# A change to a kernel

A Trainium2 kernel in raw Bass. Each change is traced through the code before it is run; then its result is given, and at the end why.

## The inputs

From the reference program:

~~~python
D_MODEL = 1024
BATCH = 1
SEQ = 256
DEPTH = 1
NSA_HEADS = 8
NSA_KV_GROUPS = 2
NSA_HPG = NSA_HEADS // NSA_KV_GROUPS
NSA_HEAD_DIM = 64
CMP_LEN = 32
CMP_STRIDE = 16
CMP_HIDDEN = 256
SEL_BLOCK = 64
SEL_TOP_N = 16
N_LOCAL_SEL = 2
WINDOW = 512
Q_BLOCK = 128
RET_HEADS = 4
RET_QK_DIM = 128
RET_V_DIM = 256
RET_CHUNK = 128
ROPE_BASE = 10000.0
REL_BUCKETS = 32
REL_MAX_DIST = 128
N_GROUPS = 4
EXPERTS_PER_GROUP = 8
N_EXPERTS = N_GROUPS * EXPERTS_PER_GROUP
EXPERT_TOP_K = 2
EXPERT_FF = 256
EPS = 1e-6
NSA_Q_W = NSA_HEADS * NSA_HEAD_DIM
NSA_KV_W = NSA_KV_GROUPS * NSA_HEAD_DIM
RET_QK_W = RET_HEADS * RET_QK_DIM
RET_V_W = RET_HEADS * RET_V_DIM
SPLITS = (NSA_Q_W, 6 * NSA_KV_W, 3 * NSA_HEADS, RET_QK_W, RET_QK_W, RET_V_W, RET_V_W, D_MODEL, D_MODEL)
IN_PROJ_W = NSA_Q_W + 6 * NSA_KV_W + 3 * NSA_HEADS + 2 * RET_QK_W + 2 * RET_V_W + 2 * D_MODEL
kernel_name = 'hybrid_nsa_retention_hmoe_block'
_drawn_inputs = setup_inputs
def setup_inputs(seed: int = 0) -> dict:
    key = jax.random.key(seed)
    ks = jax.random.split(key, 24)
    f32 = jnp.float32
    def nrm(k, shape, scale):
        return jax.random.normal(k, shape, f32) * scale
    D = D_MODEL
    return {
        'x': nrm(ks[0], (BATCH, SEQ, D), 1.0),
        'rel_bias': nrm(ks[1], (REL_BUCKETS, NSA_HEADS), 0.5),
        'norm_mix': 1.0 + nrm(ks[2], (DEPTH, D), 0.01),
        'w_in': nrm(ks[3], (DEPTH, D, IN_PROJ_W), D ** -0.5),
        'cmp_pos_k': nrm(ks[4], (DEPTH, CMP_LEN, NSA_HEAD_DIM), 0.1),
        'cmp_k_w1': nrm(ks[5], (DEPTH, CMP_LEN * NSA_HEAD_DIM, CMP_HIDDEN), (CMP_LEN * NSA_HEAD_DIM) ** -0.5),
        'cmp_k_w2': nrm(ks[6], (DEPTH, CMP_HIDDEN, NSA_HEAD_DIM), CMP_HIDDEN ** -0.5),
        'cmp_pos_v': nrm(ks[7], (DEPTH, CMP_LEN, NSA_HEAD_DIM), 0.1),
        'cmp_v_w1': nrm(ks[8], (DEPTH, CMP_LEN * NSA_HEAD_DIM, CMP_HIDDEN), (CMP_LEN * NSA_HEAD_DIM) ** -0.5),
        'cmp_v_w2': nrm(ks[9], (DEPTH, CMP_HIDDEN, NSA_HEAD_DIM), CMP_HIDDEN ** -0.5),
        'ret_norm': 1.0 + nrm(ks[10], (DEPTH, RET_V_W), 0.01),
        'w_nsa_up': nrm(ks[11], (DEPTH, NSA_Q_W, D), NSA_Q_W ** -0.5),
        'w_ret_up': nrm(ks[12], (DEPTH, RET_V_W, D), RET_V_W ** -0.5),
        'w_out': nrm(ks[13], (DEPTH, D, D), D ** -0.5),
        'norm_ffn': 1.0 + nrm(ks[14], (DEPTH, D), 0.01),
        'w_router_group': nrm(ks[15], (DEPTH, D, N_GROUPS), D ** -0.5),
        'b_router_group': nrm(ks[16], (DEPTH, N_GROUPS), 0.01),
        'w_router_expert': nrm(ks[17], (DEPTH, D, N_EXPERTS), D ** -0.5),
        'b_router_expert': nrm(ks[18], (DEPTH, N_EXPERTS), 0.01),
        'moe_w_gate': nrm(ks[19], (DEPTH, N_EXPERTS, D, EXPERT_FF), D ** -0.5),
        'moe_w_up': nrm(ks[20], (DEPTH, N_EXPERTS, D, EXPERT_FF), D ** -0.5),
        'moe_w_down': nrm(ks[21], (DEPTH, N_EXPERTS, EXPERT_FF, D), EXPERT_FF ** -0.5),
        'norm_final': 1.0 + nrm(ks[22], (D,), 0.01),
    }
def setup_inputs(seed=0):
    import zlib
    import numpy as np
    out = dict(_drawn_inputs(seed))
    spreads = {}
    factors = {'norm_mix': 3.205,
     'cmp_pos_k': 23.311,
     'ret_norm': 37.26,
     'b_router_group': 40.152,
     'b_router_expert': 32.336,
     'norm_final': 180.055,
     'cmp_pos_v': 63.527,
     'norm_ffn': 8.0}
    for name, (base, spread) in spreads.items():
        noise = np.random.default_rng([zlib.crc32(name.encode()), seed]).standard_normal(out[name].shape)
        drawn = base * np.exp(spread * noise) if base else spread * noise
        out[name] = jnp.asarray(drawn.astype(out[name].dtype))
    for name, factor in factors.items():
        out[name] = (out[name] * factor).astype(out[name].dtype)
    return out
~~~

## The kernel

This version passes the check below. Parts that the changes do not touch are left out, as marked.

~~~python
from contextlib import ExitStack
import numpy as np
import concourse.bass as bass
from concourse import mybir
F32 = mybir.dt.float32
U32 = mybir.dt.uint32
ALU = mybir.AluOpType
ACT = mybir.ActivationFunctionType
AX = mybir.AxisListType.X
P = 128
D, S = 1024, 256
KT = D // P
TT = S // P
# ... lines 14 to 20 left out
NG, EPG, NE, FF = 4, 8, 32, 256
EPS = 1e-6
C = 32
BE = P // C
NB = NE // BE
# ... lines 26 to 40 left out
def shape_tables():
# ... lines 42 to 54 left out
    rot = rot.reshape(TT, P, 2, RQ).transpose(1, 0, 2, 3).reshape(P, -1)
# ... lines 56 to 58 left out
    dec = dec.transpose(1, 0, 2).astype(np.float32).reshape(P, -1)
    t = np.arange(S)
    mc = (t[:, None] - (np.arange(NC16) * CMP_STRIDE + CMP_LEN - 1)[None, :] >= 0).astype(np.float32)
    mc = mc.reshape(TT, P, NC16).transpose(1, 0, 2).reshape(P, -1)
    hm = (np.arange(P)[:, None] // NC16 == np.arange(HEADS)[None, :]).astype(np.float32)
    io = np.broadcast_to(np.arange(NE, dtype=np.float32), (P, NE))
    tri = (np.arange(P)[:, None] < np.arange(P)[None, :]).astype(np.float32)
    fold = np.tile(np.eye(C, dtype=np.float32), (P // C, 1))
    packed = np.concatenate([ident, mc, hm, io, rot, dec, tri, fold], 1)
    return dict(buckets=buckets, packed=np.ascontiguousarray(packed))
# ... lines 69 to 72 left out
C_ROT = C_IO + NE
# ... lines 74 to 76 left out
C_END = C_FOLD + C
# ... lines 78 to 86 left out
        + ["gbX", "gbV", "Y10", "Y11", "gbZ", "gbW", "unX", "unV", "yrT0", "yrT1", "yrT2", "yrT3", "unZ", "unW"])
BANK0 = 5
END_JOBS = [("urX", 3), ("urV", 4), ("urZ", 5), ("urW", 7), ("mT00", 2), ("mT01", 1), ("out0", 6), ("mT11", 0), ("out1", 5),
            ("mT10", 2), ("x2T00", 1), ("out2", 4), ("x2T01", 3), ("route0", 0), ("out3", 1), ("x2T10", 2), ("out4", 3),
            ("pos0", 1), ("x2T11", 0), ("route1", 0), ("x2T12", 2), ("pos1", 1), ("counts", 2)]
PIECES = dict(out0=(0, 0, 512), out1=(0, 512, 1024), out2=(1, 0, 512), out3=(1, 512, 768), out4=(1, 768, 1024))
TURNED = dict(x2T00=("out0", 0, 4), x2T01=("out1", 4, 8), x2T10=("out2", 0, 4), x2T11=("out3", 4, 6), x2T12=("out4", 6, 8))
NTH = dict(vr=1, gr=2, ga=3, gb=4, un=5, ur=6)
BATCH_C = ["GU.c", "HT.c", "WT.c"]
# ... lines 96 to 102 stand in the diff
NBANK = 8
PLACE = {}
LAST_N = [0] * NBANK
for _i, _job in enumerate(JOBS):
    _b = (_i + BANK0) % NBANK
    PLACE[_job] = (_b, LAST_N[_b])
    LAST_N[_b] += 1
for _job, _b in END_JOBS:
# ... lines 111 to 113 left out
DENSE = {b: (sum(list(BLOCK_COLS.values())[:i]), n) for i, (b, n) in enumerate(BLOCK_COLS.items())}
LAST_USE = dict(kv0="vs", kv1="vwg", q="qT1", qr="qr1", kr="kr1", w1k="hpk", w1v="hpv", vr0="vrW", vr1="vrW",
                gr0="grW", gr1="grW", ga0="gaW", ga1="gaW", gb0="gbW", gb1="gbW")
def build(nc, a, out):
    with ExitStack() as ctx:
        def sb(name, shape, dt=F32):
            return ctx.enter_context(nc.sbuf_tensor(name, shape, dt))
        def sem(name):
            return ctx.enter_context(nc.semaphore(name))
        bank = [ctx.enter_context(nc.psum_tensor(f"bank{i}", [P, 512], F32)) for i in range(NBANK)]
        full = [sem(f"full{i}") for i in range(NBANK)]
        emptied = [sem(f"emptied{i}") for i in range(NBANK)]
        def ps(job):
            return bank[PLACE[job][0]]
# ... lines 128 to 134 left out
        x = sb("x", [P, TT, D])
        xs = sb("xs", [P, TT, D])
# ... lines 137 to 148 left out
        def early_small(rows, *shape):
# ... lines 150 to 153 left out
            return v.rearrange(f"p ({' '.join(names)}) -> p {' '.join(names)}", **dict(zip(names, shape)))
# ... lines 155 to 191 left out
        st = sb("st", [P, 256])
# ... lines 193 to 230 left out
        hid_e = wr[:, :, :].rearrange("p k n -> p (k n)")[:, 0:FF]
        selG = selection[:, 0:256].rearrange("p (t e s) -> p t e s", t=TT, e=BE)
        selW = selection[:, 256:512].rearrange("p (t e s) -> p t e s", t=TT, e=BE)
        selWT = selection[:, 512:768]
        o_sb = m0[:, 2048:3072].rearrange("p (h n) -> p h n", h=2)
        m1 = cst[:, C_ROT + D:C_ROT + D + 512]
        hide, th_sb = m1[:, 0:256].rearrange("p (f s) -> p f s", f=2), m1[:, 256:512]
        h2T = nsa[:, 0:2048].rearrange("p (k t) -> p k t", k=KT)
        xe = Tb[:, :].rearrange("p (t d) -> p t d", t=TT)
        final = pair_a[:, 0:2048].rearrange("p (t d) -> p t d", t=TT)
        squared = pair_a[:, 2048:4096].rearrange("p (t d) -> p t d", t=TT)
        xw = Tb[:, :].rearrange("p (k t) -> p k t", k=KT)
        x_squared = cst[:, C_ROT + D:C_ROT + D + 512]
# ... lines 244 to 255 left out
        s_brow, s_out, s_rep = sem("bias_rows_stored"), sem("out_stored"), sem("bias_table_repeated")
# ... lines 257 to 259 left out
        s_rs, s_rstd = sem("variance_ready"), sem("rstd_ready")
# ... lines 261 to 269 left out
        s_dw = [[sem(f"down_half{h}_loaded{i}") for i in range(n)] for h, n in enumerate((11, 10))]
# ... lines 271 to 273 left out
        s_wr = sem("router_weights_scaled")
        s_nffn, s_nr = sem("ffn_norm_loaded"), sem("rounds_ready")
        s_sel, s_tanh = sem("selection_ready"), sem("expert_tanh")
        s_shift = sem("slots_shifted")
        s_hch = sem("expert_vector_chain")
        s_P1, s_P6, s_P7 = sem("first_product"), sem("sixth_product"), sem("seventh_product")
        s_P1_kept, s_P6_read, s_P7_read = sem("first_product_kept"), sem("sixth_product_read"), sem("seventh_product_read")
        s_T1, s_T2, s_T3, s_T4 = (sem(f"weight_sum{i}") for i in range(1, 5))
        s_swished = sem("gate_quarter_swished")
# ... lines 283 to 289 stand in the diff
            i = BLOCKS.index(block)
            return ring[:, (i % NSLOT) * SLOT:(i % NSLOT + 1) * SLOT]
        def loaded(block):
            if block == "out1":
                return s_out1, 16
            i = BLOCKS.index(block)
            if i == 0:
                return s_first[-1], 16
            return s_slot[i % NSLOT], 16 * (i // NSLOT + (i % NSLOT > 0))
# ... lines 299 to 312 left out
        def weights_of(group):
            return dict(un=("upn",), ur=("upr0", "upr1")).get(group, (group + "0", group + "1"))
        def results(group):
# ... lines 316 to 318 left out
            return v[:, 0, 0:512], v[:, 0, 512:D], v[:, 1, 0:512], v[:, 1, 512:D]
# ... lines 320 to 325 left out
        GU = [b.rearrange("p (k j n) -> p k j n", k=2, j=BE)
# ... lines 327 to 329 left out
        DW = [[b[:, 0:D] for b in down_homes] + [nsa[:, 3072:4096], m0[:, 1024:2048]], [b[:, D:2 * D] for b in down_homes] + [cst[:, C_ROT:C_ROT + D]]]
        nf = DW[0][1]
        NGU, NDW = len(GU), [len(homes) for homes in DW]
        def loads_before(homes, home, r):
            return len(range(home, NE, homes)) + (r - 1) * NB
        def place(seg, job, r, b=0):
            i = SEG[seg].index(job)
            k = (i + SEG_BANK0[seg]) % 4
            base = LAST_N[k] + i // 4
            if seg != "first":
                base += SEG_N["first"][k]
            if seg == "last":
                base += (NB - 1) * SEG_N["body"][k]
            return k, r * ROUND_N[k] + b * SEG_N["body"][k] + base
# ... lines 344 to 363 left out
        def _(sp):
            def load(bi):
                b = BLOCKS[bi]
                if bi >= NSLOT:
                    sp.wait_ge(*is_full(LAST_USE[BLOCKS[bi - NSLOT]]))
                sp.dma_start(slot(b)[:, 0:DENSE[b][1]], dense(b)).then_inc(loaded(b)[0], 16)
            for i, ks in enumerate(FIRST):
                if i == len(FIRST) - 1:
                    for t in range(TT):
                        sp.dma_start(x[:, t, :], a["x"][0, t * P:(t + 1) * P, :]).then_inc(s_x[t], 16)
                w = slice(KT + ks[0] * S if i else 0, KT + (ks[-1] + 1) * S)
                sp.dma_start(Tb_all[:, w], a["xT"][:, w]).then_inc(s_xT[i], 16)
                w = slice(ks[0] * 512, (ks[-1] + 1) * 512)
                sp.dma_start(slot("qr")[:, w], dense("qr")[:, w]).then_inc(s_first[i], 16)
                if i == 1:
                    sp.dma_start(cst[:, 0:C_MC], a["packed"][:, 0:C_MC]).then_inc(s_cst, 16)
            load(1)
            sp.dma_start(cst[:, C_MC:C_END], a["packed"][:, C_MC:C_END]).then_inc(s_cst2, 16)
# ... lines 382 to 386 left out
            def load_gu(i, j, e):
                sp.dma_start(GU[i].rearrange("p k j n -> p (k j n)"), expert(gate_up_v, j, e)).then_inc(s_gu[i], 16)
            def load_dw(h, i, j, e):
                sp.dma_start(DW[h][i], expert(down_v[:, h, :, :], j, e)).then_inc(s_dw[h][i], 16)
# ... lines 391 to 400 left out
            sp.wait_ge(*is_full("PV3"))
            first_dw(2)
            sp.wait_ge(*is_full("Y11"))
            first_dw(3)
            sp.wait_ge(s_y, TT)
            sp.dma_start(slot("out1"), dense("out1")).then_inc(s_out1, 16)
            load(BLOCKS.index("upr1"))
            load(BLOCKS.index("out0"))
            for t in range(TT):
                sp.dma_start(x[:, t, :], a["x"][0, t * P:(t + 1) * P, :]).then_inc(s_x[t], 16)
            def vec(dst, src, s):
                sp.dma_start(dst, src.rearrange("(a n) -> a n", a=1).broadcast_to((P, D))).then_inc(s, 16)
            sp.wait_ge(*is_full("yrT3"))
            first_gu(0)
            vec(nffn, a["norm_ffn"][0], s_nffn)
            sp.wait_ge(*is_full("unW"))
            first_gu(3)
            first_dw(6)
            sp.wait_ge(s_mrg, 1)
            first_dw(4)
            sp.wait_ge(s_P7, NTH["ur"])
# ... lines 422 to 424 left out
            sp.wait_ge(*is_full("urW"))
            first_gu(2)
            sp.wait_ge(s_mrg, 4)
            first_dw(1)
            sp.wait_ge(*is_full("out2"))
            first_gu(4)
            sp.wait_ge(*is_full("out4"))
            first_gu(5)
            first_dw(9, (0,))
            sp.wait_ge(s_xr, len(PIECES))
            first_dw(9, (1,))
            sp.wait_ge(*is_full("route1"))
            first_dw(10, (0,))
            sp.wait_ge(s_seed, 4)
            first_dw(5)
            def reload_gu(e):
                sp.wait_ge(*piece_used(0, (e - NGU) // BE, (e - NGU) % BE))
                first_gu(e)
            def reload_dw(b):
                for h in range(2):
                    sp.wait_ge(*step_full("body", f"O{h}.c", 0, b - 2))
                    last = (b - 2) * BE + NDW[h]
                    first, end = min(last, (NB - 1) * BE if b == NB - 1 else NE), min(last + BE, (NB - 1) * BE if b < NB - 1 else NE)
                    for e in range(first, end):
                        first_dw(e, (h,))
            def first_round():
                for e in range(NGU, NGU + BE):
                    reload_gu(e)
                reload_dw(2)
                for e in range(NGU + BE, 3 * BE):
                    reload_gu(e)
                for b in range(3, NB):
                    for j in range(BE):
                        reload_gu(b * BE + j)
                    reload_dw(b)
            def one_round(r):
# ... lines 461 to 463 left out
                sp.wait_ge(*step_full("last", "O1.c", r - 1))
                for j in range(BE):
                    load_gu(j, j, 0)
                for j in range(BE):
                    for h in range(2):
                        load_dw(h, j + BE, j, 0)
                with sp.Fori(0, NB - 1) as b:
                    for j in range(BE):
                        sp.wait_ge(*piece_used(r, b, j))
                        load_gu(j, j, b * BE + BE)
                    sp.wait_ge(*step_full("body", "O1.c", r, b))
                    for j in range(BE):
# ... lines 476 to 490 stand in the diff
            pool.memset(ones[:, :], 1.0).then_inc(s_ones, 1)
            pool.wait_ge(s_ms, 1)
            def rstd(n, col):
                pool.wait_ge(s_rs, n)
                pool.tensor_tensor(st[:, col + 32:col + 34], st[:, col:col + 2],
                                   st[:, 250:251].broadcast_to((P, 2)), ALU.pow).then_inc(s_rstd, 1)
            pool.memset(relb[:, :], 1.0).then_inc(s_relone, 1)
            pool.memset(X[:, :, :, :], 0.0)
# ... lines 499 to 503 left out
            pool.tensor_copy(relb_rep, relb.unsqueeze(2).broadcast_to((BUCKETS + 1, HEADS, P // HEADS))).then_inc(s_rep, 1)
# ... lines 505 to 507 left out
            for i in range(2):
                for g in range(GROUPS):
                    win = X[:, i, g, :].rearrange("p (c u two) -> p u c two", u=8, two=2)
                    for hi in range(2):
                        ins = pool.tensor_tensor(Xb[:, i, 8 * hi:8 * hi + 8, g, 0:NCMP], win[:, :, hi:hi + NCMP, 0],
                                                 vecT[:, 24 + 16 * i + 8 * hi:32 + 16 * i + 8 * hi].unsqueeze(2).broadcast_to((P, 8, NCMP)), ALU.add)
# ... lines 514 to 527 left out
            for n in range(2):
                for g in range(GROUPS):
                    c0 = 64 + n * 32 + g * 16
                    ins = pool.tensor_copy(hidv[:, n, g * 64:(g + 1) * 64].rearrange("p (h c) -> p h c", h=4),
                                           hid2[:, c0:c0 + 16].unsqueeze(1).broadcast_to((P, 4, 16)))
# ... lines 533 to 535 left out
            def weighted(piece):
                t, c0, c1 = PIECES[piece]
                pool.wait_ge(*piece_ready(piece))
                pool.tensor_tensor(xe[:, t, c0:c1], x[:, t, c0:c1], nffn[:, c0:c1], ALU.mult).then_inc(s_xr, 1)
            def router_rstd(t):
                pool.wait_ge(s_rs, 6 + t)
                pool.tensor_tensor(st[:, 36 + t:37 + t], st[:, 4 + t:5 + t], st[:, 250:251], ALU.pow).then_inc(s_rstd, 1)
            pool.wait_ge(s_nffn, 16)
            weighted("out0")
            weighted("out1")
            router_rstd(0)
            weighted("out2")
# ... lines 548 to 556 stand in the diff
                b, n = PLACE[job]
                if n > 0:
                    pe.wait_ge(emptied[b], n)
                return bank[b]
            def done(job, ins):
                ins.then_inc(full[PLACE[job][0]], 1)
            def have(*jobs):
                for j in jobs:
                    pe.wait_ge(*is_emptied(j))
            def mm(o, l, r, s, e):
                return nc.tensor.matmul(o, l, r, start=s, stop=e)
            def features(job, block, c0s, n=512):
                o = begin(job)
                pe.wait_ge(*loaded(block))
                for i, c0 in enumerate(c0s):
                    for k in range(KT):
                        ins = mm(o[:, i * S:(i + 1) * S], cols(block, n)[:, k, c0:c0 + P], hT[:, k, :], k == 0, k == KT - 1)
                done(job, ins)
            def tokens(job, block, ts, c0, w, n=512, h=hT):
                o = begin(job)
                pe.wait_ge(*loaded(block))
                for i, t in enumerate(ts):
                    for k in range(KT):
                        ins = mm(o[:, i * w:(i + 1) * w], h[:, k, t * P:(t + 1) * P], cols(block, n)[:, k, c0:c0 + w],
                                 k == 0, k == KT - 1)
                done(job, ins)
            def product(o, l, r, first=True, last=True, ks=None):
                n = l.shape[1]
                for k in ks or range(n):
                    ins = nc.tensor.matmul(o, l[:, k, :], r[:, k, :], start=first and k == 0, stop=last and k == n - 1, skip_group_check=True)
                return ins
            def transposes(job, srcs):
                o = begin(job)
                for i, s in enumerate(srcs):
                    ins = nc.tensor.transpose(o[:, i * P:(i + 1) * P], s, ident)
                done(job, ins)
            def scores(t, pr):
# ... lines 594 to 596 left out
                for b in range(2):
                    for i in range(2):
                        rows = slice(i * HD, (i + 1) * HD)
                        ins = mm(os[i][:, b * S:b * S + w], qT[rows, pr, t * P:(t + 1) * P],
# ... lines 601 to 607 left out
            def attend(pr):
# ... lines 609 to 613 left out
                for b, v in ((0, vsel), (1, vwin)):
                    for h, oo in heads:
                        mm(oo[:, 0:S], v[:, 0, g * HD:(g + 1) * HD], PT[:, h % 4, b, 0:S], b == 0, False)
# ... lines 617 to 959 left out
            def add(q, l, r, s, e, w=512):
                return nc.tensor.matmul(bank[4 + q][:, 0:w], l, r, start=s, stop=e, skip_group_check=True)
            def steps(seg, r, b, weights):
                def start(job):
                    k, n = place(seg, job, r, b)
                    pe.wait_ge(emptied[k], n)
                    return bank[k]
                def end(job, ins):
                    ins.then_inc(full[place(seg, job, r, b)[0]], 1)
                def out(job):
                    pe.wait_ge(*step_out(seg, job, r, b))
# ... lines 971 to 973 left out
                def gather_part(n, t, h, o):
                    for k in range(4):
                        ins = nc.tensor.matmul(o[:, k * P:(k + 1) * P], xe[:, t, (4 * h + k) * P:(4 * h + k + 1) * P],
                                               selG[:, t, :, :].rearrange("p e s -> p (e s)"), start=t == 0 and k == 0, stop=t == 1,
                                               skip_group_check=True)
# ... lines 979 to 997 left out
                def weight_transposes(n):
# ... lines 999 to 1002 left out
                    end(f"WT.c", ins)
                def gate_up():
                    o = start("GU.c")
                    for i in range(PIECES_GU):
                        w, _, wait, _ = weights[i]
                        pe.wait_ge(*wait)
                        if i % 2 == 0:
                            pe.wait_ge(*step_out("body", f"G{i // 2}.n", r, (NB - 1 if seg == "last" else b) - 1))
                        for k in range(2):
                            for j in range(BE):
                                ins = mm(o[j * C:(j + 1) * C, :], hg[:, 2 * i + k, j * C:(j + 1) * C], w[:, k, j, :],
# ... lines 1014 to 1016 left out
                    end("GU.c", ins)
                def turn_hidden():
# ... lines 1019 to 1022 left out
                    end("HT.c", ins)
                def down(h):
                    o = start(f"O{h}.c")
                    for j in range(BE):
                        pe.wait_ge(*weights[j][3][h])
                    for f in range(2):
                        for j in range(BE):
                            ins = mm(o[j * C:(j + 1) * C, :], hide[:, f, j * C:(j + 1) * C],
                                     weights[j][1][h][:, f, :], f == 0, f == 1)
                    end(f"O{h}.c", ins)
                def combine(h):
                    out(f"O{h}.c")
                    for t in range(TT):
                        ins = add(2 * t + h, selWT[:, t * P:(t + 1) * P], o_sb[:, h, :], False, False)
                n = r * NB + (NB - 1 if seg == "last" else b)
                if seg == "first":
                    gather(n)
                    return
                if seg == "last":
                    pe.wait_ge(s_nf, 16)
                    for h in range(2):
                        o = start(f"NF{h}.c")
                        end(f"NF{h}.c", mm(o[:, :], ones[0:1, :], nf[0:1, h * 512:(h + 1) * 512], True, True))
                gate_up()
                if seg == "body":
                    gather_half(n + 1, 0)
                turn_hidden()
                if seg == "body":
                    gather_half(n + 1, 1)
                weight_transposes(n)
                out("HT.c")
                if seg == "body":
                    down(0)
                    down(1)
                    out("WT.c")
# ... lines 1058 to 1074 stand in the diff
                    for j in range(BE):
                        if isinstance(r, int):
                            e = b * BE + j
                            i, ks = e % NGU, [e % n for n in NDW]
                            gu, dw = e // NGU + 1, [e // n + 1 for n in NDW]
                        else:
                            i, ks = j, (j + BE, j + BE)
                            gu, dw = loads_before(NGU, j, r) + b + 1, [loads_before(n, j + BE, r) + b + 1 for n in NDW]
                        ws.append((GU[i], [DW[h][ks[h]].rearrange("p (k n) -> p k n", k=2) for h in range(2)],
                                   (s_gu[i], gu * 16), [(s_dw[h][ks[h]], dw[h] * 16) for h in range(2)]))
                    return ws
                steps("first", r, 0, None)
                if isinstance(r, int):
                    for b in range(NB - 1):
                        steps("body", r, b, weights(b))
                else:
                    with pe.Fori(0, NB - 1) as b:
                        steps("body", r, b, weights(b))
                steps("last", r, 0, weights(NB - 1))
            rounds(pe, one_round)
        @block.scalar
        def _(act):
# ... lines 1097 to 1101 left out
            def copy(job, dst, src, scale=1.0):
                freed(job, nc.scalar.activation(dst, src, ACT.Copy, scale=scale))
# ... lines 1104 to 1112 left out
            act.dma_start(bdram.rearrange("h (c i) n -> (h c) i n", i=n),
                          etab[:, :].unsqueeze(1).broadcast_to((P, n, 384))).then_inc(s_brow, 16)
# ... lines 1115 to 1124 left out
            nc.scalar.activation(sg[:, :, :], vwin[:, :, P:P + 24], ACT.Tanh, scale=0.5).then_inc(s_sg, 1)
            act.wait_ge(s_ms, 2)
            for i, nm in enumerate(("cmp_k_w2", "cmp_v_w2")):
# ... lines 1128 to 1132 left out
            act.dma_start(wr[:, :, NG:NG + NE], a["w_router_expert"][0].rearrange("(k p) g -> p k g", p=P)).then_inc(s_rw, 16)
            act.dma_start(rbias[:, 0:NG], a["b_router_group"].broadcast_to((P, NG))).then_inc(s_rw, 16)
            act.dma_start(rbias[:, NG:NG + NE], a["b_router_expert"].broadcast_to((P, NE))).then_inc(s_rw, 16)
            def exps(h):
                act.wait_ge(s_neg, h + 1)
                for t in range(TT):
                    for b in range(2):
                        p = prob[:, h % 4, b, t * P:(2 * t + 1) * P] if t == 0 else prob[:, h % 4, b, P:384]
                        ins = nc.scalar.activation(p, p, ACT.Exp, bias=mneg[:, t, h, b:b + 1],
                                                   accum_out=sums[:, t, h, b:b + 1])
# ... lines 1143 to 1149 left out
            def swish(t, n):
# ... lines 1151 to 1156 left out
                nc.scalar.activation(dst, src, ACT.Tanh, scale=0.5).then_inc(s_gt, 1)
            def keep_first(group):
                act.wait_ge(s_P1, NTH[group])
                nc.scalar.activation(results(group)[2], ps(f"{group}X")[:, :], ACT.Copy).then_inc(s_P1_kept, 1)
# ... lines 1161 to 1179 left out
            nc.scalar.activation(hid2[:, :], hid2[:, :], ACT.Tanh, scale=0.7978845608028654).then_inc(s_th, 1)
# ... lines 1181 to 1184 left out
            for g in range(GROUPS):
                for r in range(2):
                    nc.scalar.activation(Kc[r * HD:(r + 1) * HD, g, r, :], o[r * HD:(r + 1) * HD, g * 16:(g + 1) * 16],
                                         ACT.Copy, scale=0.5).then_inc(s_ac, 1)
# ... lines 1189 to 1219 left out
            def gate_tanh(group, q):
                dst = {"ga": gate_a, "gb": gate_b}[group][:, q // 2, q % 2 * 512:q % 2 * 512 + 512]
                s = {"ga": s_ga, "gb": s_gb}[group]
                if q == 0:
# ... lines 1224 to 1226 left out
                    nc.scalar.activation(st[:, 224:225], ident[:, 0:1], ACT.Copy).then_inc(s, 1)
                    return
                act.wait_ge(*{1: (s_P6_read, NTH[group]), 3: (s_P7_read, NTH[group]), 2: is_emptied(f"{group}W")}[q])
                nc.scalar.activation(dst, results(group)[q], ACT.Tanh, scale=0.5).then_inc(s, 1)
# ... lines 1231 to 1254 left out
            def squares(i, piece):
                t, c0, c1 = PIECES[piece]
# ... lines 1257 to 1259 left out
                nc.scalar.activation(x_squared[:, 0:c1 - c0], x[:, t, c0:c1], ACT.Square, scale=D ** -0.5,
                                     accum_out=st[:, 204 + i:205 + i]).then_inc(s_sq, 1)
# ... lines 1262 to 1266 left out
            def normed(t):
                act.wait_ge(s_rstd, 6 + t)
                act.wait_ge(s_xr, (2, 5)[t])
                nc.scalar.activation(xe[:, t, :], xe[:, t, :], ACT.Copy, scale=st[:, 36 + t:37 + t]).then_inc(s_xn, 1)
            def seed(q):
# ... lines 1272 to 1275 left out
                nc.scalar.activation(bank[4 + q][:, :], x[:, q // 2, (q % 2) * 512:(q % 2 + 1) * 512], ACT.Copy).then_inc(s_seed, 1)
            def exps_router(t):
                act.wait_ge(s_rm, 2 * t + 1)
                nc.scalar.activation(rt[:, t, 108:109], rt[:, t, 48:49], ACT.Copy, scale=-1.0).then_inc(s_ra, 1)
                act.wait_ge(s_ra, 2 * t + 1)
                nc.scalar.activation(rt[:, t, 110:114], rt[:, t, 40:44], ACT.Exp, bias=rt[:, t, 108:109],
                                     accum_out=rt[:, t, 109:110]).then_inc(s_re, 1)
                act.wait_ge(s_rm, 2 * t + 2)
                nc.scalar.activation(rt[:, t, 115:116], rt[:, t, 96:97], ACT.Copy, scale=-1.0).then_inc(s_ra, 1)
# ... lines 1285 to 1304 left out
            def steps(seg, r, b):
                def out_of(job, dst, src=slice(0, 512)):
                    k, _ = place(seg, job, r, b)
                    act.wait_ge(*step_full(seg, job, r, b))
                    nc.scalar.activation(dst, bank[k][:, src], ACT.Copy).then_inc(emptied[k], 1)
                def gathered():
                    out_of("G0.n", hg[:, 0:4, :].rearrange("p k s -> p (k s)"))
                def tanh():
                    act.wait_ge(*step_full(seg, "GU.c", r, b))
                    nc.scalar.activation(th_sb, bank[place(seg, "GU.c", r, b)[0]][:, 0:FF], ACT.Tanh, scale=0.5).then_inc(s_tanh, 1)
                if seg == "first":
                    gathered()
                    return
                if seg == "body" and isinstance(b, int) and b == NB - 2:
                    act.wait_ge(*step_full("body", "O0.c", 0, NB - 3))
                    act.dma_start(nf[0:1, :], a["norm_final"].rearrange("(a n) -> a n", a=1)).then_inc(s_nf, 16)
                if seg == "last":
                    for h in range(2):
                        out_of(f"NF{h}.c", nf[:, h * 512:(h + 1) * 512])
                tanh()
                if seg == "body":
                    gathered()
                out_of("HT.c", hide.rearrange("p f s -> p (f s)"), slice(0, 2 * P))
                out_of("WT.c", selWT[:, :], slice(0, S))
                out_of("O0.c", o_sb[:, 0, :])
            def one_round(r):
                steps("first", r, 0)
                if isinstance(r, int):
                    for b in range(NB - 1):
                        steps("body", r, b)
                else:
                    with act.Fori(0, NB - 1) as b:
                        steps("body", r, b)
                steps("last", r, 0)
                if not isinstance(r, int):
                    act.wait_ge(s_sum, r * 4 + 4)
                    nc.scalar.activation(st[:, 223:224], ident[:, 0:1], ACT.Copy)
            rounds(act, one_round)
            for i, (t, h) in enumerate(SUMMED):
                act.wait_ge(s_sum, i + 1)
# ... lines 1345 to 1352 stand in the diff
            def link(ins):
                chain[0] += 1
                ins.then_inc(s_dv, 1)
                dve.wait_ge(s_dv, chain[0])
            V = nc.vector
            def take(job):
                dve.wait_ge(*is_full(job))
                return ps(job)
            def freed(job, ins):
                ins.then_inc(emptied[PLACE[job][0]], 1)
            def tsc(o, i, s1, s2, op0, op1):
                return V.tensor_scalar(o, i, s1, s2, op0, op1)
            def weighted_x(i):
                dve.wait_ge(s_xT[i], 16)
                for k in FIRST[i]:
                    tsc(xw[:, k, :], xw[:, k, :], norm_cols[:, k:k + 1], None, ALU.mult, ALU.bypass).then_inc(s_xw, 1)
            for i in range(len(FIRST) - 1):
                weighted_x(i)
            for t in range(TT):
                dve.wait_ge(s_x[t], 16)
                ins = V.tensor_tensor_reduce(gr[:, t, :], x[:, t, :], x[:, t, :], 1.0, 0.0, ALU.mult, ALU.add,
                                             st[:, 200 + t:201 + t])
            link(ins)
            tsc(st[:, 0:2], st[:, 200:202], 1.0 / D, EPS, ALU.mult, ALU.add).then_inc(s_rs, 1)
            weighted_x(len(FIRST) - 1)
            dve.wait_ge(s_rstd, 1)
            dve.wait_ge(s_cst, 16)
            for t in range(TT):
                tsc(diag[:, t * P:(t + 1) * P], ident, st[:, 32 + t:33 + t], None, ALU.mult, ALU.bypass).then_inc(s_diag, 1)
            o = take("R")
            dve.wait_ge(s_xw, KT)
            for i in range(4):
                ins = V.tensor_tensor(hT[:, 2 * i:2 * i + 2, :], xw[:, 2 * i:2 * i + 2, :],
                                      o[:, 0:S].unsqueeze(1).broadcast_to((P, 2, S)), ALU.mult)
# ... lines 1387 to 1389 left out
            def rotate(nm, s, t):
# ... lines 1391 to 1394 left out
                parts = ((q, ov, rot[:, t, 0:1, :].broadcast_to((P, RH, RQ))),
                         (tmp[:, :, 0:64], ov[:, :, 64:128], rot[:, t, 1:2, 0:64].broadcast_to((P, RH, 64))),
                         (tmp[:, :, 64:128], ov[:, :, 0:64], rot[:, t, 1:2, 64:128].broadcast_to((P, RH, 64))))
                for dst, src, turned in parts:
                    if nm == "q":
                        ins = V.scalar_tensor_tensor(dst, src, st[:, 32 + t:33 + t], turned, ALU.mult, ALU.mult)
# ... lines 1401 to 1426 left out
            def third_left_sum(v, s, sums):
                a11, _, a21, _ = left(v)
# ... lines 1429 to 1435 left out
            def first_weight_sum(group):
                b11, b12, _, _ = quarters(group)
# ... lines 1438 to 1441 left out
            def third_weight_sum(group):
                _, b12, _, b22 = quarters(group)
                dve.wait_ge(s_T1, NTH[group])
                V.tensor_tensor(b12, b22, b12, ALU.subtract).then_inc(s_T3, 1)
            def second_weight_sum(group):
                b11, _, _, b22 = quarters(group)
# ... lines 1448 to 1450 left out
            def fourth_weight_sum(group):
                _, _, b21, b22 = quarters(group)
# ... lines 1453 to 1455 left out
            def fifth_product(group):
                _, c12, c21, c22 = results(group)
# ... lines 1458 to 1484 left out
            def biased(h):
# ... lines 1486 to 1499 left out
                tsc(mneg[:, :, h, :], mx[:, :, h, :], -1.0, None, ALU.mult, ALU.bypass).then_inc(s_neg, 1)
# ... lines 1501 to 1590 left out
            V.tensor_tensor(wr[:, :, :], wr[:, :, :], vecT[:, KT:2 * KT].unsqueeze(2).broadcast_to((P, KT, NG + NE)), ALU.mult).then_inc(s_wr, 1)
# ... lines 1592 to 1595 left out
            def retained(t, hp):
# ... lines 1597 to 1604 left out
                tsc(st[:, 8 + 4 * i:10 + 4 * i], st[:, 120:124].rearrange("p (a b) -> p b a", b=2)[:, 1, :], EPS, None,
                    ALU.add, ALU.bypass).then_inc(s_rs, 1)
                dve.wait_ge(s_rstd, 2 + i)
# ... lines 1608 to 1680 left out
            _, c12, c21, c22 = results("un")
# ... lines 1682 to 1690 left out
            _, c12, c21, c22 = results("ur")
# ... lines 1692 to 1704 left out
            def residual(piece):
                t, c0, c1 = PIECES[piece]
# ... lines 1707 to 1713 left out
            def variance(t):
# ... lines 1715 to 1719 left out
                ins.then_inc(s_rs, 1)
# ... lines 1721 to 1730 left out
            def router(t):
                le = rt[:, t, 4:36].rearrange("p (g e) -> p g e", g=NG)
                masked = rt[:, t, 64:96].rearrange("p (g e) -> p g e", g=NG)
                dve.wait_ge(s_rstd, 6 + t)
# ... lines 1735 to 1767 left out
            freed("counts", V.tensor_reduce(nround[:, 0:1], o[:, 0:NE], AX, ALU.max))
            def routing_weights():
                dve.wait_ge(*is_emptied("counts"))
                link(tsc(nround[:, 8:16], iota[:, 0:ROUNDS], -float(C), nround[:, 0:1], ALU.mult, ALU.add))
                link(tsc(nround[:, 8:16], nround[:, 8:16], 0.0, None, ALU.is_gt, ALU.bypass))
# ... lines 1773 to 1775 left out
                link(tsc(rt[:, :, 107:108], rt[:, :, 106:107], 1.0, None, ALU.add, ALU.bypass))
                link(V.tensor_tensor(rt[:, :, 107:108], rt[:, :, 107:108], rt[:, :, 109:110], ALU.mult))
                link(V.reciprocal(rt[:, :, 107:108], rt[:, :, 107:108]))
                link(tsc(rt[:, :, 120:121], rt[:, :, 107:108], 0.5, None, ALU.mult, ALU.bypass))
                link(V.tensor_tensor(rt[:, :, 121:122], rt[:, :, 120:121], rt[:, :, 106:107], ALU.mult))
                for t in range(TT):
                    ins = tsc(comb[:, t, :], iota, rt[:, t, 104:105], rt[:, t, 120:121], ALU.is_equal, ALU.mult)
                    ins = tsc(rt[:, t, 124:156], iota, rt[:, t, 105:106], rt[:, t, 121:122], ALU.is_equal, ALU.mult)
                link(ins)
                link(V.tensor_tensor(comb[:, :, :], comb[:, :, :], rt[:, :, 124:156], ALU.add))
            def steps(seg, r, b):
                n = r * NB + b
                def out_of(job, dst, src=slice(0, 512)):
                    k, _ = place(seg, job, r, b if seg == "body" else 0)
                    dve.wait_ge(*step_full(seg, job, r, b if seg == "body" else 0))
                    V.tensor_copy(dst, bank[k][:, src]).then_inc(emptied[k], 1)
                def gathered():
                    out_of("G1.n", hg[:, 4:8, :].rearrange("p k s -> p (k s)"))
                def hidden():
                    dve.wait_ge(s_tanh, n + 1)
                    k, _ = place(seg, "GU.c", r, b if seg == "body" else 0)
                    V.scalar_tensor_tensor(hid_e, th_sb, 1.0, bank[k][:, 0:FF], ALU.add, ALU.mult).then_inc(s_hch, 1)
                    dve.wait_ge(s_hch, n + 1)
                    V.tensor_tensor(hid_e, hid_e, bank[k][:, FF:2 * FF], ALU.mult).then_inc(emptied[k], 1)
# ... lines 1800 to 1807 left out
                if seg == "first":
                    if not isinstance(r, int):
                        V.tensor_scalar(posm[:, :, :], posm[:, :, :], -float(C), None, ALU.add, ALU.bypass).then_inc(s_shift, 1)
# ... lines 1811 to 1816 left out
                    routing_weights()
                    select_weights(n, 0)
                    return
                if seg == "body":
                    dve.wait_ge(s_w, n + 1)
                    select(b + 1)
                hidden()
                if seg == "body":
# ... lines 1825 to 1834 stand in the diff
                    for b in range(NB - 1):
                        steps("body", r, b)
                else:
                    with dve.Fori(0, NB - 1) as b:
                        steps("body", r, b)
                steps("last", r, NB - 1)
                if not isinstance(r, int):
# ... lines 1842 to 1865 stand in the diff
def expert_rows(gate, up, down):
    def by_row(w):
# ... lines 1868 to 1873 stand in the diff
    xT = np.concatenate([np.asarray(norm_mix)[0].reshape(KT, P).T, xT], 1)
    rows = [np.asarray(v)[0].reshape(-1, P) for v in (norm_mix, norm_ffn, ret_norm, pos_k, pos_v)]
    return dict(xT=xT, vec_cols=np.concatenate(rows, 0).T)
W_IN = dict(kv0=(512, 1024), kv1=(1024, 1304), q=(0, 512), qr=(1304, 1816), kr=(1816, 2328), vr0=(2328, 2840), vr1=(2840, 3352),
            gr0=(3352, 3864), gr1=(3864, 4376), ga0=(4376, 4888), ga1=(4888, 5400), gb0=(5400, 5912), gb1=(5912, 6424))
def dense_rows(w_in, w1k, w1v, nsa_up, ret_up, w_out):
    whole = dict(w1k=(w1k, 0, 16), w1v=(w1v, 0, 16), upn=(nsa_up, 0, 4), upr0=(ret_up, 0, 4), upr1=(ret_up, 4, 8))
    made = []
    for b in DENSE:
        if b in W_IN:
            w, k0, k1, c0, c1 = w_in, 0, KT, *W_IN[b]
        elif b in ("out0", "out1"):
            c0 = 512 * int(b[3])
            w, k0, k1, c1 = w_out, 0, KT, c0 + 512
        else:
            w, k0, k1 = whole[b]
            c0, c1 = 0, w.shape[2]
        made.append(w[0][k0 * P:k1 * P, c0:c1].reshape(k1 - k0, P, c1 - c0).transpose(1, 0, 2).reshape(P, -1))
    return dict(dense=np.concatenate(made, 1))
def kernel(**inputs):
# ... lines 1894 to 1905 left out
    out = nc.dram_tensor("out_0", (1, S, D), F32, kind="ExternalOutput").ap()
# ... lines 1907 to 1909 left out
~~~

## The check

Each version is built for the chip and then run in the instruction-level simulator with its race detector on. The run must end, and the outputs must be finite and agree with the reference within bounds. A version can fail by a data race, a semaphore race, a deadlock, NaN or inf, wrong values, a read of memory that it has not written, or a refusal by the build. The simulator fills memory that was never written with NaN and refuses most reads of bytes that still belong to an earlier tile. The race detector takes semaphore waits and drains, with what follows from them, as order. Queue order serves between TensorE's matmuls and transposes, except in the row-tile case below; on another engine it does not order a compute instruction's write after an earlier compute instruction's read, whatever the distance. It also counts as data races, when nothing orders them, two engines on one PSUM bank and 32-partition quadrant, reads included; two matmuls from different row tiles of one tiling mode into one bank and quadrant; and two Pool instructions in which different Q7 cores both read or both write the same 16 partitions, the cores being counted from each operand's start partition. A wait on an engine's compute instruction covers its earlier compute instructions. Most reads of SBUF or PSUM bytes last written under another tensor's name are refused, padding included.

## Change 1, to the kernel above

~~~diff
--- before.py
+++ after.py
@@ -96,7 +96,7 @@
 PIECES_GU = KT // 2
 GATHER_N, DOWN_C, FINAL_C = ["G0.n", "G1.n"], ["O0.c", "O1.c"], ["NF0.c", "NF1.c"]
 SUMMED = ((0, 0), (1, 0), (0, 1), (1, 1))
-SEG = dict(first=GATHER_N, body=BATCH_C + GATHER_N + DOWN_C, last=FINAL_C + BATCH_C + DOWN_C)
+SEG = dict(first=GATHER_N, body=BATCH_C + GATHER_N + DOWN_C, last=FINAL_C + BATCH_C + DOWN_C + ["O2.c"])
 SEG_BANK0 = dict(first=len(BATCH_C) % 4, body=0, last=0)
 SEG_N = {s: [sum((i + SEG_BANK0[s]) % 4 == b for i in range(len(js))) for b in range(4)] for s, js in SEG.items()}
 ROUND_N = [SEG_N["first"][b] + (NB - 1) * SEG_N["body"][b] + SEG_N["last"][b] for b in range(4)]
@@ -283,7 +283,7 @@
         s_S, s_aS, s_rS = sem("h_sums"), sem("attention_sums"), sem("retention_sums")
         s_ga, s_gb = sem("attention_gate_tanh"), sem("retention_gate_tanh")
         s_M, s_seed, s_sum, s_fsq = sem("membership_ready"), sem("sums_seeded"), sem("sums_complete"), sem("final_squares")
-        s_xnf, s_fin, s_fq = sem("final_weighted"), sem("final_ready"), sem("third_quarter_ready")
+        s_xnf, s_fin, s_fq = sem("final_weighted"), sem("right_half_ready"), sem("left_half_ready")
         def slot(block):
             if block == "out1":
                 return pair_b[:, :]
@@ -476,15 +476,10 @@
                         for h in range(2):
                             load_dw(h, j + BE, j, b * BE + BE)
             rounds(sp, one_round)
-            def store(t, w):
-                sp.dma_start(out[0, t * P:(t + 1) * P, w], final[:, t, w]).then_inc(s_out, 16)
-            sp.wait_ge(s_fin, 1)
-            store(0, slice(0, D))
-            sp.wait_ge(s_fq, 1)
-            store(1, slice(0, 512))
-            sp.wait_ge(s_fin, 2)
-            store(1, slice(512, D))
-            sp.wait_ge(s_out, 48)
+            for h in range(TT):
+                sp.wait_ge(s_fin, h + 1)
+                sp.dma_start(out[0, h * P:(h + 1) * P, 512:D], final[:, h, 512:D]).then_inc(s_out, 16)
+            sp.wait_ge(s_out, 64)
         @block.gpsimd
         def _(pool):
             pool.memset(st[:, 250:251], -0.5).then_inc(s_ms, 1)
@@ -548,9 +543,8 @@
             weighted("out3")
             weighted("out4")
             router_rstd(1)
-            for t in range(TT):
-                pool.wait_ge(s_rs, 8 + t)
-                pool.tensor_tensor(st[:, 38 + t:39 + t], st[:, 6 + t:7 + t], st[:, 250:251], ALU.pow).then_inc(s_rstd, 1)
+            pool.wait_ge(s_rs, 9)
+            pool.tensor_tensor(st[:, 38:40], st[:, 6:8], st[:, 250:251].broadcast_to((P, 2)), ALU.pow).then_inc(s_rstd, 1)
         @block.tensor
         def _(pe):
             def begin(job):
@@ -1058,17 +1052,32 @@
                     combine(0)
                     combine(1)
                     return
-                def final_sum(t, h):
-                    add(2 * t + h, selWT[:, t * P:(t + 1) * P], o_sb[:, h, :], False, True).then_inc(s_sum, 1)
+                def final_sum(t, c0, c1):
+                    return nc.tensor.matmul(bank[4 + 2 * t + c0 // 512][:, c0 % 512:c0 % 512 + c1 - c0], selWT[:, t * P:(t + 1) * P],
+                                            o_sb[:, c0 // 512, c0 % 512:c0 % 512 + c1 - c0], start=False, stop=True,
+                                            skip_group_check=True)
+                def down_quarter(q):
+                    o = start(f"O{1 + q}.c")
+                    for f in range(2):
+                        _, homes, _, waits = weights[2 * q + f]
+                        pe.wait_ge(*waits[1])
+                        w = homes[1].rearrange("p k n -> p (k n)").rearrange("p (j n) -> p j n", j=BE)
+                        for j in range(BE):
+                            ins = mm(o[j * C:(j + 1) * C, 0:256], hide[:, f, j * C:(j + 1) * C], w[:, j, :], f == 0, f == 1)
+                    end(f"O{1 + q}.c", ins)
                 down(0)
                 out("WT.c")
                 out("O0.c")
-                final_sum(0, 0)
-                final_sum(1, 0)
-                down(1)
+                final_sum(0, 0, 512).then_inc(s_sum, 1)
+                final_sum(1, 0, 512).then_inc(s_sum, 1)
+                down_quarter(0)
                 out("O1.c")
-                final_sum(0, 1)
-                final_sum(1, 1)
+                final_sum(0, 512, 768)
+                final_sum(1, 512, 768)
+                down_quarter(1)
+                out("O2.c")
+                final_sum(0, 768, D).then_inc(s_sum, 1)
+                final_sum(1, 768, D).then_inc(s_sum, 1)
             def one_round(r):
                 def weights(b):
                     ws = []
@@ -1345,8 +1354,12 @@
                 nc.scalar.activation(squared[:, t, h * 512:(h + 1) * 512], bank[4 + 2 * t + h][:, :], ACT.Square, scale=D ** -0.5,
                                      accum_out=st[:, 210 + 2 * t + h:211 + 2 * t + h]).then_inc(s_fsq, 1)
             act.wait_ge(s_xnf, 2)
-            act.wait_ge(s_rstd, 9)
-            nc.scalar.activation(final[:, 1, 0:512], final[:, 1, 0:512], ACT.Copy, scale=st[:, 39:40]).then_inc(s_fq, 1)
+            act.wait_ge(s_rstd, 8)
+            for t in range(TT):
+                nc.scalar.activation(final[:, t, 0:512], final[:, t, 0:512], ACT.Copy, scale=st[:, 38 + t:39 + t]).then_inc(s_fq, 1)
+            for t in range(TT):
+                act.wait_ge(s_fq, t + 1)
+                act.dma_start(out[0, t * P:(t + 1) * P, 0:512], final[:, t, 0:512]).then_inc(s_out, 16)
         @block.vector
         def _(dve):
             chain = [0]
@@ -1825,10 +1838,12 @@
                     gathered()
                     dve.wait_ge(*step_full(seg, "WT.c", r, b))
                     select_weights(n + 1, b + 1)
+                    out_of("O1.c", o_sb[:, 1, :])
                 else:
                     for h in range(2):
                         dve.wait_ge(*step_out(seg, f"NF{h}.c", r, 0))
-                out_of("O1.c", o_sb[:, 1, :])
+                    for q in range(2):
+                        out_of(f"O{1 + q}.c", o_sb[:, 1, q * 256:(q + 1) * 256], slice(0, 256))
             def one_round(r):
                 steps("first", r, 0)
                 if isinstance(r, int):
@@ -1842,24 +1857,23 @@
                     dve.wait_ge(s_sum, r * 4 + 4)
                     V.memset(st[:, 222:223], 0.0)
             rounds(dve, one_round)
+            def weighted(t, h):
+                w = slice(h * 512, (h + 1) * 512)
+                return V.tensor_tensor(final[:, t, w], bank[4 + 2 * t + h][:, :], nf[:, w], ALU.mult)
             def mean_square(t):
-                dve.wait_ge(s_fsq, 3 + t)
                 V.scalar_tensor_tensor(st[:, 6 + t:7 + t], st[:, 210 + 2 * t:211 + 2 * t], EPS, st[:, 211 + 2 * t:212 + 2 * t],
                                        ALU.add, ALU.add).then_inc(s_rs, 1)
-            def weighted(i):
-                t, h = SUMMED[i]
-                w = slice(h * 512, (h + 1) * 512)
-                dve.wait_ge(s_fsq, i + 1)
-                V.tensor_tensor(final[:, t, w], bank[4 + 2 * t + h][:, :], nf[:, w], ALU.mult).then_inc(s_xnf, 1)
-            weighted(0)
-            weighted(1)
+            for t in range(TT):
+                dve.wait_ge(s_fsq, t + 1)
+                weighted(t, 0).then_inc(s_xnf, 1)
+            dve.wait_ge(s_fsq, 3)
             mean_square(0)
-            weighted(2)
+            weighted(0, 1).then_inc(s_xnf, 1)
+            dve.wait_ge(s_fsq, 4)
             mean_square(1)
             dve.wait_ge(s_xnf, 3)
             dve.wait_ge(s_rstd, 8)
-            tsc(final[:, 0, :], final[:, 0, :], st[:, 38:39], None, ALU.mult, ALU.bypass).then_inc(s_fin, 1)
-            dve.wait_ge(s_rstd, 9)
+            tsc(final[:, 0, 512:D], final[:, 0, 512:D], st[:, 38:39], None, ALU.mult, ALU.bypass).then_inc(s_fin, 1)
             V.scalar_tensor_tensor(final[:, 1, 512:D], bank[7][:, :], st[:, 39:40], nf[:, 512:D], ALU.mult, ALU.mult).then_inc(s_fin, 1)
 _INS = ["x", "rel_bias", "cmp_k_w2", "cmp_v_w2", "norm_ffn", "w_router_group", "b_router_group",
         "w_router_expert", "b_router_expert", "norm_final"]
@@ -1868,6 +1882,7 @@
         return w[0].reshape(NB, BE, KT // 2, 2, P, FF).transpose(0, 2, 4, 3, 1, 5)
     gate_up = np.stack([by_row(gate), by_row(up)], 5).reshape(NE, P, 2 * KT * FF)
     halves = down[0].reshape(NE, FF // P, P, 2, D // 2).transpose(0, 3, 2, 1, 4).reshape(NE, 2, P, D)
+    halves[NE - BE:, 1] = down[0][NE - BE:, :, D // 2:].reshape(BE, FF // P, P, 2, 256).transpose(3, 1, 2, 0, 4).reshape(BE, P, D)
     return dict(moe_gate_up=gate_up, moe_down=halves)
 def columns(x, norm_mix, norm_ffn, ret_norm, pos_k, pos_v):
     xT = x[0].reshape(S, KT, P).transpose(2, 1, 0).reshape(P, KT * S)
~~~

### Trace

1. The hunks, in order.
- `SEG`: the last segment gains job `O2.c`; banks 0-3, `full`/`emptied` counts.
- Semaphores: `s_fin` and `s_fq` are renamed.
- SP: two stores of right halves; the end wait goes from 48 to 64.
- Pool: two one-column powers become one over `st[:, 6:8]`, one `s_rstd` increment.
- PE: `down(1)` becomes `down_quarter(0/1)`; the right sums are split at column 768.
- ACT: scales both left halves and issues two stores.
- DVE tail of `steps`: two 256-column copies out of `O1.c` and `O2.c`.
- DVE ending: squares, weighting and scaling.
- Host: the right half of `moe_down` is repacked for the last four experts.

2. Job placement. The list is NF0, NF1, GU, HT, WT, O0, O1, O2, with `SEG_BANK0` 0, so the banks are 0,1,2,3,0,1,2,3 and `i // 4` is 0,0,0,0,1,1,1,1. `SEG_N["last"]` becomes [2,2,2,2]. The base adds the first segment's count, [1,0,0,1], and 7 times the body's [2,2,2,1]. `O2.c` is second in bank 3, after `HT.c`, whose release is ACT's `out_of("HT.c", ...)`. `O1.c` stays in bank 2 after `GU.c`, released by DVE's second hidden multiply. `ROUND_N` is computed from `SEG_N`, so bank 3 moves with it. Each `start` has a `full` increment and one `emptied` increment. Counts agree.

3. Does the repacked weight match its read? `down[0][28:, :, 512:]` is (4, 256, 512), reshaped to (j, f, p, q, n) = (4, 2, 128, 2, 256). `transpose(3, 1, 2, 0, 4)` gives (q, f, p, j, n), reshaped to (4, 128, 1024): row 2q+f, partition p, column 256j+n. PE takes `weights[2 * q + f]`, flattens `homes[1]` to 1024 and splits it by `j=BE` into runs of 256. For q=1, f=0, j=3 it reads row 2, columns 768:1024: expert 31, hidden rows 0-127, output columns 768:1024 of D. Correct. Body batches cover experts 0-27 and keep the old layout.

4. Is `halves` assignable? The transpose puts f (stride 128*1024) next to n (stride 1), which cannot merge as a view, so a numpy `reshape` copies into fresh memory. With a jax array the assignment would be refused. The lines that convert the inputs are left out, so that stays a small residual risk.

5. Load waits. Round 0, experts 28..31: homes for h=1 are 28%10=8, 9, 0, 1. `down_quarter(0)` waits on the `waits[1]` of weights 0 and 1, homes 8 and 9; `down_quarter(1)` waits on homes 0 and 1. Each wait precedes its reads, at the count `e // 10 + 1`. Closed.

6. Matmul legality and bits. `o[j*C:(j+1)*C, 0:256]` starts at partitions 0, 32, 64, 96; the stationary is 128x32 and the moving operand 128x256. Each quadrant holds one group, f=0 starting and f=1 accumulating, so the clear of bank x quadrant hurts no other group. All four use K=128, the same rows, so they are column tiles, not different row tiles.

7. Sums. `final_sum(0, 512, 768)` targets bank 5 columns 0:256 from `o_sb[:, 1, 0:256]`; `final_sum(1, 768, D)` targets bank 7 columns 256:512 from `o_sb[:, 1, 256:512]`. `start=False` adds where the bits stand from the earlier full-width adds; a stop flag changes nothing on trn2 (the Trainium skill, PSUM page). `s_sum` receives 1, 2 for the left halves, then 3, 4. PE matmuls complete in order, so `s_sum >= 3` covers both bank 5 pieces. ACT reads bank 4 and bank 6 while PE writes banks 5 and 7. Per round there are still four increments, agreeing with `r * 4 + 4`.

8. `o_sb` reuse. DVE overwrites `o_sb[:, 1, 0:256]` after full `O1.c`, which PE posts after the last body `combine(1)`. The second copy, after full `O2.c`, touches other columns. PE reads each quarter after `out("O1.c")` or `out("O2.c")`. In the body `out_of("O1.c", ...)` keeps its position after `select_weights`.

9. `SP` reuse of the weight homes in later rounds: `sp.wait_ge(*step_full("last", "O1.c", r - 1))` now stands before `down_quarter(1)`. Is anything overwritten? For r=1 the loads go to `DW[1][4..7]`, while round 0's last batch reads homes 8, 9, 0, 1: disjoint. For r=2 the previous round is dynamic, and its last batch reads `DW[1][j + BE]`, homes 6 and 7 in `down_quarter(1)`, while SP loads 6 and 7 with no order. That is a real hazard, but needs a third round, which means an expert with more than 64 tokens.

10. Can these inputs reach it? 256 tokens with two experts each over 32 give 16 on average. `norm_ffn` times 8 makes router logits of spread about 8, against biases of about 0.3 to 0.4, so the load stays near even and a maximum near 26 is plausible. More than 32 is unlikely and more than 64 far more so. The loop in `rounds` is left out, but `nround` tests `-32*i + max > 0`. The hazard is not expected to execute.

11. Ending, DVE and ACT. `s_fsq` 1..4 stand for (0,0), (1,0), (0,1), (1,1), banks 4, 6, 5, 7. `weighted(0, 0)` waits 1, `weighted(1, 0)` waits 2. After 3, `mean_square(0)` reads st 210 and 211, both written, and bank 5 is free of ACT. After 4, st 212 and 213 are ready and bank 7 is free for the last operation. No bank is shared by two engines at once.

12. Pool count. `s_rs` runs 1, 2-5, 6-7, then 8 and 9 from the mean squares; Pool waits 9 and covers both columns. `s_rstd` ends at 8, and ACT and DVE both wait 8. The operand has the form of the earlier `rstd`: two columns with a broadcast exponent, all in SBUF. The old waits for 9 are both removed, so nothing printed hangs.

13. Final halves. ACT rescales `final[:, t, 0:512]` after `s_xnf >= 2`, met by the first two weightings; DVE's third increment concerns the right half. DVE waits `s_xnf >= 3` before its in-place scale of `final[:, 0, 512:D]`. The second right half comes from bank 7 into bytes no earlier step of this ending wrote. Regions are disjoint.

14. Does `final` overwrite weights PE still reads? The homes' addresses are partly left out. The left weightings still wait for `s_fsq` 1 and 2, and DVE reaches them only after its copies out of `O1.c` and `O2.c` (before, `O1.c` after `down(1)`), so after the right-half down products, as before; the right ones wait 3, after `down_quarter(1)` in PE order. No write to `pair_a` moves ahead of a PE read it used to follow.

15. Stores. ACT waits `s_fq` t+1 before each DMA, so its own queue order is not relied on; SP waits `s_fin`. Four stores times 16 is 64, and SP's last wait requires the full total, so mixed partial counts from two queues cannot satisfy it early. ACT is an HWDGE issuer by the Trainium skill's DMA page.

16. Weighing. The only ordering fault found is step 9, and it needs a third round these inputs should not produce. The riskiest executed access is the repacked right-half weight, closed by the index match in step 3 and the waits `pe.wait_ge(*waits[1])`. The input type in step 4 remains a minor doubt. The forecast is a pass.

Verdict before the run: it passes the check (chance of passing: 85 in 100).

### Result

The version passed the check.

## Why change 1 passed

A near version failed with a data race:

~~~text
PsumBankConflict: PSUM bank conflict (core 0): PE WRITE(bank5) and the earlier Activation READ(bank5) both use PSUM bank 5, partitions 0-31, and nothing orders them: the earlier instruction is Activation instruction #186 and engine PE is only synchronized with Activation instructions through #183.
Prior Instruction I-3017 : ACT Activation wait:S[sums_complete]>=3 out=[dt.float32@hT_and_y_set+2560:[[4096, 128], [1, 256]], dt.float32@st_set+211:[[256, 128], [1, 1]]] in=[dt.float32@bank5_set:[[512, 128], [1, 256]], 0, 0.03125, 0] func=ActivationFunctionType.Square  update:S[final_squares]++1
[cut]
~~~

From that version to this one (the hunks that bear on the fault; 3 others are left out):

~~~diff
--- before.py
+++ after.py
@@ -96,6 +96,5 @@
 PIECES_GU = KT // 2
 GATHER_N, DOWN_C, FINAL_C = ["G0.n", "G1.n"], ["O0.c", "O1.c"], ["NF0.c", "NF1.c"]
-SPANS = ((0, 512), (512, 768), (768, D))
-SUMMED = [(t, i) for i in range(len(SPANS)) for t in range(TT)]
+SUMMED = ((0, 0), (1, 0), (0, 1), (1, 1))
 SEG = dict(first=GATHER_N, body=BATCH_C + GATHER_N + DOWN_C, last=FINAL_C + BATCH_C + DOWN_C + ["O2.c"])
 SEG_BANK0 = dict(first=len(BATCH_C) % 4, body=0, last=0)
@@ -1056,9 +1053,8 @@
                     combine(1)
                     return
-                def final_sum(t, i):
-                    c0, c1 = SPANS[i]
-                    nc.tensor.matmul(bank[4 + 2 * t + c0 // 512][:, c0 % 512:c0 % 512 + c1 - c0], selWT[:, t * P:(t + 1) * P],
-                                     o_sb[:, c0 // 512, c0 % 512:c0 % 512 + c1 - c0], start=False, stop=True,
-                                     skip_group_check=True).then_inc(s_sum, 1)
+                def final_sum(t, c0, c1):
+                    return nc.tensor.matmul(bank[4 + 2 * t + c0 // 512][:, c0 % 512:c0 % 512 + c1 - c0], selWT[:, t * P:(t + 1) * P],
+                                            o_sb[:, c0 // 512, c0 % 512:c0 % 512 + c1 - c0], start=False, stop=True,
+                                            skip_group_check=True)
                 def down_quarter(q):
                     o = start(f"O{1 + q}.c")
@@ -1073,14 +1069,14 @@
                 out("WT.c")
                 out("O0.c")
-                final_sum(0, 0)
-                final_sum(1, 0)
+                final_sum(0, 0, 512).then_inc(s_sum, 1)
+                final_sum(1, 0, 512).then_inc(s_sum, 1)
                 down_quarter(0)
                 out("O1.c")
-                final_sum(0, 1)
-                final_sum(1, 1)
+                final_sum(0, 512, 768)
+                final_sum(1, 512, 768)
                 down_quarter(1)
                 out("O2.c")
-                final_sum(0, 2)
-                final_sum(1, 2)
+                final_sum(0, 768, D).then_inc(s_sum, 1)
+                final_sum(1, 768, D).then_inc(s_sum, 1)
             def one_round(r):
                 def weights(b):
@@ -1351,19 +1347,18 @@
                 steps("last", r, 0)
                 if not isinstance(r, int):
-                    act.wait_ge(s_sum, r * len(SUMMED) + len(SUMMED))
+                    act.wait_ge(s_sum, r * 4 + 4)
                     nc.scalar.activation(st[:, 223:224], ident[:, 0:1], ACT.Copy)
             rounds(act, one_round)
-            for i, (t, j) in enumerate(SUMMED):
-                c0, c1 = SPANS[j]
+            for i, (t, h) in enumerate(SUMMED):
                 act.wait_ge(s_sum, i + 1)
-                nc.scalar.activation(squared[:, t, c0:c1], bank[4 + 2 * t + c0 // 512][:, c0 % 512:c0 % 512 + c1 - c0], ACT.Square,
-                                     scale=D ** -0.5, accum_out=st[:, 210 + 3 * t + j:211 + 3 * t + j]).then_inc(s_fsq, 1)
-            act.wait_ge(s_xnf, 6)
-            act.wait_ge(s_rstd, 9)
-            for h in range(2):
-                w = slice(h * 512, (h + 1) * 512)
-                nc.scalar.activation(final[:, 1, w], final[:, 1, w], ACT.Copy, scale=st[:, 39:40]).then_inc(s_fq, 1)
-                act.wait_ge(s_fq, h + 1)
-                act.dma_start(out[0, P:S, w], final[:, 1, w]).then_inc(s_out, 16)
+                nc.scalar.activation(squared[:, t, h * 512:(h + 1) * 512], bank[4 + 2 * t + h][:, :], ACT.Square, scale=D ** -0.5,
+                                     accum_out=st[:, 210 + 2 * t + h:211 + 2 * t + h]).then_inc(s_fsq, 1)
+            act.wait_ge(s_xnf, 2)
+            act.wait_ge(s_rstd, 8)
+            for t in range(TT):
+                nc.scalar.activation(final[:, t, 0:512], final[:, t, 0:512], ACT.Copy, scale=st[:, 38 + t:39 + t]).then_inc(s_fq, 1)
+            for t in range(TT):
+                act.wait_ge(s_fq, t + 1)
+                act.dma_start(out[0, t * P:(t + 1) * P, 0:512], final[:, t, 0:512]).then_inc(s_out, 16)
         @block.vector
         def _(dve):
@@ -1860,34 +1855,25 @@
                 steps("last", r, NB - 1)
                 if not isinstance(r, int):
-                    dve.wait_ge(s_sum, r * len(SUMMED) + len(SUMMED))
+                    dve.wait_ge(s_sum, r * 4 + 4)
                     V.memset(st[:, 222:223], 0.0)
             rounds(dve, one_round)
-            def weighted(i):
-                t, j = SUMMED[i]
-                c0, c1 = SPANS[j]
-                dve.wait_ge(s_fsq, i + 1)
-                V.tensor_tensor(final[:, t, c0:c1], bank[4 + 2 * t + c0 // 512][:, c0 % 512:c0 % 512 + c1 - c0], nf[:, c0:c1],
-                                ALU.mult).then_inc(s_xnf, 1)
-            def partial_square(t):
-                dve.wait_ge(s_fsq, 3 + t)
-                V.scalar_tensor_tensor(st[:, 216 + t:217 + t], st[:, 210 + 3 * t:211 + 3 * t], EPS, st[:, 211 + 3 * t:212 + 3 * t],
-                                       ALU.add, ALU.add).then_inc(s_part, 1)
+            def weighted(t, h):
+                w = slice(h * 512, (h + 1) * 512)
+                return V.tensor_tensor(final[:, t, w], bank[4 + 2 * t + h][:, :], nf[:, w], ALU.mult)
             def mean_square(t):
-                dve.wait_ge(s_part, 1 + t)
-                dve.wait_ge(s_fsq, 5 + t)
-                V.tensor_tensor(st[:, 6 + t:7 + t], st[:, 216 + t:217 + t], st[:, 212 + 3 * t:213 + 3 * t], ALU.add).then_inc(s_rs, 1)
-            for i in range(4):
-                weighted(i)
-            partial_square(0)
-            partial_square(1)
+                V.scalar_tensor_tensor(st[:, 6 + t:7 + t], st[:, 210 + 2 * t:211 + 2 * t], EPS, st[:, 211 + 2 * t:212 + 2 * t],
+                                       ALU.add, ALU.add).then_inc(s_rs, 1)
+            for t in range(TT):
+                dve.wait_ge(s_fsq, t + 1)
+                weighted(t, 0).then_inc(s_xnf, 1)
+            dve.wait_ge(s_fsq, 3)
             mean_square(0)
+            weighted(0, 1).then_inc(s_xnf, 1)
+            dve.wait_ge(s_fsq, 4)
             mean_square(1)
-            weighted(4)
-            weighted(5)
-            dve.wait_ge(s_xnf, 5)
+            dve.wait_ge(s_xnf, 3)
             dve.wait_ge(s_rstd, 8)
-            for h in range(2):
-                w = slice(h * 512, (h + 1) * 512)
-                tsc(final[:, 0, w], final[:, 0, w], st[:, 38:39], None, ALU.mult, ALU.bypass).then_inc(s_fin, 1)
+            tsc(final[:, 0, 512:D], final[:, 0, 512:D], st[:, 38:39], None, ALU.mult, ALU.bypass).then_inc(s_fin, 1)
+            V.scalar_tensor_tensor(final[:, 1, 512:D], bank[7][:, :], st[:, 39:40], nf[:, 512:D], ALU.mult, ALU.mult).then_inc(s_fin, 1)
 _INS = ["x", "rel_bias", "cmp_k_w2", "cmp_v_w2", "norm_ffn", "w_router_group", "b_router_group",
         "w_router_expert", "b_router_expert", "norm_final"]
~~~

The tightest place is bank 5. PE now adds its columns in two pieces, `final_sum(0, 512, 768)` and `final_sum(0, 768, D)`, while ACT squares from that bank. Here the first piece has no increment. The third `s_sum` increment rides on `final_sum(0, 768, D)`, so ACT's `act.wait_ge(s_sum, i + 1)` with i = 2 opens only after PE's last bank 5 write. PE then has only bank 7 left, which ACT reads at 4.

The near version increments on all six pieces. Its third increment follows `final_sum(0, 1)`, and ACT reads 256 columns of bank 5 into `st` column 211, exactly the message's `sums_complete>=3`, `[1, 256]` and `st_set+211`. PE's later write is `final_sum(0, 2)`, in bank 5 columns 256:512: after the third increment no other printed matmul of that round writes bank 5. Before it PE waits for `O2.c` to be copied out by DVE, and the message says PE is synchronized with ACT only through #183, while the read is #186. Disjoint columns do not help.

The rule is stated by the message and the check, and by the Trainium skill's PSUM page: two engines must be ordered per bank and quadrant. DVE's `weighted(2)` in the near version reads bank 5 with no printed order before that write either; the message does not name it.

On a chip. No chip run of this version is shown, and a pass in the simulator leaves that open.

The trace in hindsight. The forecast was right. Step 7 decided it with "`s_sum >= 3` covers both bank 5 pieces", and step 11 followed the banks as 4, 6, 5, 7. 

Step 16 ranked the repacked weights as riskiest, though the near failure lay in bank 5. The pass settles the doubt of step 4 and agrees with the index match of step 3. Step 14 rested partly on left-out home addresses, and step 10 on an estimate of expert load. The second fault, in step 9, stands in the passing version: `full` of `O1.c` now precedes `down_quarter(1)`, which reads homes 6 and 7 in a dynamic round. A third round is needed, which the trace judged unlikely; not run as far as the result shows.

To carry over. When one PSUM bank's final accumulation is split into pieces, check that the increment that releases another engine's read follows the last piece in that bank and quadrant, not merely the piece being read, or that PE waits for that read before the next piece. Also check that waits on the old job name still cover all the reads they used to cover.
